# A change to a kernel

A Trainium2 kernel in raw Bass. Each change is traced through the code before it is run; then its result is given, and at the end why.

## The inputs

From the reference program:

~~~python
D_MODEL = 1024
BATCH = 1
SEQ = 512
DEPTH = 1
DEC_BATCH = 8
DEC_SEQ = 8
PAST_LEN = 1024
PAGE_SIZE = 128
GLA_HEADS = 4
GLA_DK = 64
GLA_DV = 128
GLA_GATE_RANK = 16
GLA_TAU = 16.0
GLA_CHUNK = 64
NSA_HEADS = 8
NSA_KV_HEADS = 2
NSA_GROUP = NSA_HEADS // NSA_KV_HEADS
NSA_HD = 64
CMP_LEN = 32
CMP_STRIDE = 16
SEL_BLOCK = 64
N_SEL = 8
WINDOW = 512
NSA_QBLOCK = 128
N_EXPERTS = 32
TOP_K = 4
D_EXPERT = 1024
SWIGLU_LIMIT = 7.0
SWIGLU_ALPHA = 1.702
MOE_BLOCK = 128
RMS_EPS = 1e-6
NEG_INF = -1e30
FORCE_SCORE = 1e4
GLA_QK_WIDTH = GLA_HEADS * GLA_DK
GLA_WIDTH = GLA_HEADS * GLA_DV
NSA_WIDTH = NSA_HEADS * NSA_HD
NSA_KV_WIDTH = 2 * NSA_KV_HEADS * NSA_HD
IN_SPLITS = (GLA_QK_WIDTH, GLA_QK_WIDTH, GLA_WIDTH, GLA_WIDTH, GLA_GATE_RANK,
             NSA_WIDTH, NSA_KV_WIDTH, NSA_KV_WIDTH, NSA_KV_WIDTH, 3 * NSA_HEADS)
D_IN = sum(IN_SPLITS)
MIX_WIDTH = GLA_WIDTH + NSA_WIDTH
kernel_name = "hymba_gla_nsa_moe_adaln_step"
~~~

The reference program's inputs, by name, type and shape:

~~~text
x_prompt: float32 [1, 512, 1024]
x_sample: float32 [8, 8, 1024]
c_prompt: float32 [1, 1024]
c_sample: float32 [8, 1024]
cache_cmp: float32 [1, 80, 128, 2, 2, 64]
cache_sel: float32 [1, 80, 128, 2, 2, 64]
state_win: float32 [1, 8, 512, 2, 2, 64]
state_gla: float32 [1, 8, 4, 64, 128]
page_table: int32 [8, 8]
w_ada: float32 [1, 1024, 6144]
b_ada: float32 [1, 6144]
g_mix: float32 [1, 1024]
g_ffn: float32 [1, 1024]
w_in: float32 [1, 1024, 2856]
w_a2: float32 [1, 16, 256]
b_a: float32 [1, 256]
g_gla: float32 [1, 128]
phi_pe: float32 [1, 2, 32, 64]
phi_w: float32 [1, 2, 2048, 64]
w_out: float32 [1, 1024, 1024]
w_router: float32 [1, 1024, 32]
b_router: float32 [1, 32]
w_gate: float32 [1, 32, 1024, 1024]
b_gate: float32 [1, 32, 1024]
w_up: float32 [1, 32, 1024, 1024]
b_up: float32 [1, 32, 1024]
w_down: float32 [1, 32, 1024, 1024]
b_down: float32 [1, 32, 1024]
g_final: float32 [1024]
~~~

## The kernel

This version passes the check below. Parts that the changes do not touch are left out, as marked.

~~~python
from contextlib import ExitStack
import numpy as np
import concourse.bass as bass
from concourse import mybir
F32 = mybir.dt.float32
F32R = mybir.dt.float32r
BF16 = mybir.dt.bfloat16
I32 = mybir.dt.int32
U32 = mybir.dt.uint32
ALU = mybir.AluOpType
ACT = mybir.ActivationFunctionType
AX = mybir.AxisListType
P = 128
D = 1024
# ... lines 15 to 18 left out
TILES = [(t * P, P) for t in range(SEQ // P)] + [(SEQ, NSEQ * TS)]
NT = len(TILES)
# ... lines 21 to 24 left out
NE, TOPK, DE = 32, 4, 1024
# ... lines 26 to 44 left out
def constants():
# ... lines 46 to 62 left out
    put("eps", np.full((P, 1), EPS, np.float32))
    put("one", np.ones((P, 1), np.float32))
# ... lines 65 to 86 left out
        self.arena = ctx.enter_context(nc.sbuf_tensor("arena", [P, ARENA], F32))
# ... lines 88 to 90 left out
    def sem(self, name, carry=False):
        s = self.nc.alloc_semaphore(name=name)
        (self.carried if carry else self.sems).append(s)
        return s
# ... lines 95 to 108 left out
    def __init__(self, core, at, end, tensor=None):
# ... lines 110 to 115 left out
def linker(engine, sem, count=None):
    count = [0] if count is None else count
    def link(ins):
        count[0] += 1
        ins.then_inc(sem, 1)
        engine.wait_ge(sem, count[0])
# ... lines 122 to 125 left out
def project(core):
# ... lines 127 to 136 left out
    hTh, hTl = (core.named(name, own.at + i * KT * NTOK, KT * NTOK).rearrange("p (k n) -> p k n", k=KT)
                for i, name in enumerate(("hT_high", "hT_low")))
# ... lines 139 to 142 left out
    shiftT, scaleT = (core.named(name, own.at + i * KT * 9, KT * 9).rearrange("p (k n) -> p k n", k=KT)
                      for i, name in enumerate(("shift_columns", "scale_columns")))
    own.take(2 * KT * 9)
    gT, stat = own.take(KT), own.take(2 * NT)
    pr = core.proj_flat
    c9, cexp, junk = pr[0:9, 0:D], pr[0:9, D:2 * D], pr[:, 2 * D:3 * D]
    hT = core.named("hT_full", core.pf + 3 * D, KT * NTOK).rearrange("p (k n) -> p k n", k=KT)
    low0 = [core.named(f"first_low{i}", core.pf + at, 4 * CW).rearrange("p (k n) -> p k n", k=4)
            for i, at in enumerate((ST * DIN - 4 * CW, NT * DIN - 4 * CW))]
# ... lines 152 to 165 left out
    s_const, s_c, s_x, s_b, s_g = (core.sem(n) for n in ("const_in", "c_in", "x_in", "b_ada_in", "g_mix_in"))
# ... lines 167 to 181 left out
    s_dve, s_act = core.sem("dve_p1"), core.sem("act_p1")
    core.s_const = s_const
    core.mod_d = nc.dram_tensor("modulation", [9, 6 * D], F32).ap()
    core.s_modout = core.sem("mod_out", carry=True)
    def loads_of(c):
        return c // 3 + (0 if c % 3 == 0 else 1)
    with nc.Block() as block:
        @block.sync
        def _(sp):
# ... lines 191 to 206 left out
            for t, (t0, n) in enumerate(TILES):
                src = io["x_prompt"][0, t0:t0 + n, :] if t < ST else io["x_sample"].rearrange("b t d -> (b t) d")
                sp.dma_start(x[0:n, t, :], src).then_inc(s_x, 16)
# ... lines 210 to 243 left out
        def _(act):
            link = linker(act, s_act)
            act.wait_ge(s_c, 32)
            act.activation(cexp, c9, ACT.Exp, scale=-1.0).then_inc(s_cexp, 1)
            act.wait_ge(s_x, 16 * NT)
            act.wait_ge(s_one, 1)
            for t, (t0, n) in enumerate(TILES):
                link(act.activation(junk[0:n, :], x[0:n, t, :], ACT.Square, accum_out=stat[0:n, t:t + 1]))
            act.wait_ge(s_const, 16)
            link(act.activation(stat[:, NT:2 * NT], stat[:, 0:NT], ACT.Ln, scale=1.0 / D, bias=core.const("eps")))
            act.activation(stat[:, NT:2 * NT], stat[:, NT:2 * NT], ACT.Exp, scale=-0.5).then_inc(s_rstd, 1)
            for t, (t0, n) in enumerate(TILES):
                act.wait_ge(s_xT, t + 1)
                act.activation(hT[:, 0:4, t0:t0 + n], x_banks(t)[:, 0], ACT.Copy).then_inc(s_xTa, 1)
            def round_weights(c):
# ... lines 259 to 261 left out
                act.activation(whigh_flat[c % 2].bitcast(F32R), wflat[c % 3], ACT.Copy).then_inc(s_wh, 1)
            act.wait_ge(s_piece, 1)
            for kt in range(KT):
                if kt % (KT // 2) == 0:
                    act.wait_ge(s_first[kt // (KT // 2)], 16)
                act.activation(whigh[0][:, kt, :].bitcast(F32R), wchunk[0][:, kt, :], ACT.Copy).then_inc(s_wh0, 1)
            for kt in range(KT):
                act.wait_ge(s_full, kt + 1)
                act.activation(hTh[:, kt, 0:SEQ].bitcast(F32R), hT[:, kt, 0:SEQ], ACT.Copy).then_inc(s_hh, 1)
            round_weights(1)
            def lower(n):
                c = ORDER[n]
                act.wait_ge(s_sp, n + 1)
                act.activation(proj[0:64, ST, c * CW:c * CW + HC], ps[0:64, n % 2, 0:HC], ACT.Copy).then_inc(s_spa, 1)
            lower(0)
            for i in range(STEPS):
# ... lines 278 to 280 left out
                if i % 2 == 0:
                    act.wait_ge(s_pj, i + 1)
                    act.activation(proj[0:TILES[t][1], t, c * CW:(c + 1) * CW], ps[0:TILES[t][1], 4 + i % 4, 0:CW],
                                   ACT.Copy).then_inc(s_pja, 1)
# ... lines 285 to 287 left out
        def _(dve):
            link = linker(dve, s_dve)
            dve.memset(stat, 1.0).then_inc(s_one, 1)
# ... lines 291 to 302 left out
            for t, (t0, n) in enumerate(TILES):
                if t >= 2:
                    dve.wait_ge(s_xT, t - 1)
                dve.tensor_scalar(tmp[0:n, t % 2, :], x[0:n, t, :], stat[0:n, NT + t:NT + t + 1], None, ALU.mult
# ... lines 307 to 373 left out
        def _(pe):
# ... lines 375 to 441 left out
            def product(c, t, kt):
                t0, n = TILES[t]
                for j, (h, w) in enumerate(terms(c, kt)):
# ... lines 445 to 474 left out
def gla(core):
# ... lines 476 to 498 left out
    s_out = core.s_state_out = core.sem("state_out", carry=True)
# ... lines 500 to 504 left out
    s_atp, s_att, s_u, s_s, s_o = (core.sem(n) for n in ("att_ps", "att_ready", "upd_ps", "state_ready", "o_ps"))
    s_kb, s_ub, s_dec, s_sb = (core.sem(n) for n in ("kb_ready", "updb_ps", "stateb_decayed", "stateb_ready"))
    s_osb, s_sq, s_ssq, s_er, s_gate = (core.sem(n) for n in ("o_copied", "o_squared", "o_sumsq", "r_sigmoid", "gate_ready"))
    s_dve, s_act = core.sem("dve_p2"), core.sem("act_p2")
    core.s_kvout = core.sem("kv_stored", carry=True)
    core.n_kvout = 0
# ... lines 511 to 535 left out
    with nc.Block() as block:
        @block.sync
        def _(sp):
            sp.dma_start(wa2[0:GRANK, :], io["w_a2"].rearrange("a r n -> (a r) n")).then_inc(s_wa, 16)
            with nc.allow_non_contiguous_dma(reason="256 biases, one per partition"):
# ... lines 541 to 572 left out
            sp.dma_start(io["out_5"].rearrange("a b (j e) d v -> (a b e d) j v", e=2), end_state).then_inc(s_out, 16)
            sp.wait_ge(s_sb, 2)
            sp.dma_start(io["out_9"].rearrange("a b (j e) d v -> (a e d) (b j) v", e=2),
                         ss.rearrange("p b j v -> p (b j) v")).then_inc(s_out, 16)
# ... lines 577 to 588 left out
        def _(pe):
            for t, (t0, n) in enumerate(TILES):
                at = ps[0:GRANK, 6, t0:t0 + n] if t < ST else ps[0:GRANK, 7, 0:n]
                pe.transpose(at, proj[0:n, t, C_GA:C_GA + GRANK], ident[0:n, 0:n]).then_inc(s_ga, 1)
            def features(t):
# ... lines 594 to 603 left out
                for i, c in enumerate((C_KS, C_KW, C_GQ, C_GQ + P)):
# ... lines 605 to 646 left out
            def outputs(t):
                pe.wait_ge(s_s, 2 * t + 1)
                for j in range(2):
                    for e in range(2):
                        for i, r in enumerate(half):
                            pe.matmul(out_at(t, e)[r, j, :], att[:, e, t, j, r], v_of(t, slice(0, P), 2 * j + e),
                                      start=True, stop=(2 * t + i == 0))
                    for i, r in enumerate(half):
# ... lines 655 to 659 left out
                if t % 2 == 1:
                    last.then_inc(s_o, 1)
# ... lines 662 to 688 left out
            last.then_inc(s_o, 1)
# ... lines 690 to 707 left out
        def _(act):
            link = linker(act, s_act)
            def move_queries(t):
                t0, n = TILES[t]
                act.wait_ge(s_ft, 2 * t + 1)
                for h in range(KVH):
                    for e in range(2):
                        act.activation(*queries(2 * (t % 2), t0, n, h, e), ACT.Copy).then_inc(s_fa, 1)
# ... lines 716 to 720 left out
            link(act.activation(e1, e1, ACT.Exp, scale=-1.0))
            act.activation(e1, e1, ACT.Ln, bias=core.const("one")).then_inc(s_l, 1)
# ... lines 723 to 726 left out
            act.activation(e1, cum, ACT.Exp, scale=g16).then_inc(s_e1, 1)
            act.wait_ge(s_df, 1)
            act.activation(kend, kend, ACT.Exp, scale=g16).then_inc(s_ke, 1)
            act.activation(e2, cum, ACT.Exp, scale=-g16).then_inc(s_e, 1)
            act.activation(dec[:, :, 0:8], cum[:, :, CHUNK - 1:SEQ:CHUNK], ACT.Exp, scale=g16)
            act.activation(dec[:, :, 8:16], cum[:, :, SEQ + TS - 1:NTOK:TS], ACT.Exp, scale=g16).then_inc(s_e, 1)
# ... lines 733 to 735 left out
            act.activation(kt[0:64, ST, :], kt_at(ST), ACT.Copy).then_inc(s_kt, 1)
            for p in range(2):
                act.wait_ge(s_ktp, p + 2)
                act.activation(kt[:, 2 * p:2 * p + 2, :].rearrange("p t n -> p (t n)"), ps[:, 6 + p, :], ACT.Copy).then_inc(s_kt, 1)
            act.wait_ge(s_kt, 1)
            for b in range(NSEQ):
                last = act.activation(kb[0:64, b, :], kt[0:64, ST, :], ACT.Copy, scale=core.const("seq_of")[0:64, b:b + 1])
            last.then_inc(s_kb, 1)
            act.wait_ge(s_o, 1)
            for e in range(2):
                act.activation(mix[0:64, ST, 0:512].rearrange("p (j e v) -> p e j v", j=2, e=2)[:, e], out_at(ST, e),
                               ACT.Copy).then_inc(s_osb, 1)
            for p in range(2):
                act.wait_ge(s_o, p + 2)
                for e in range(2):
                    dst = mix[:, 2 * p:2 * p + 2, 0:512].rearrange("p t (j e v) -> p e t j v", j=2, e=2)[:, e]
                    act.activation(dst, ps[:, 2 + 2 * p + e, :].rearrange("p (t j v) -> p t j v", t=2, j=2),
                                   ACT.Copy).then_inc(s_osb, 1)
        @block.vector
        def _(dve):
# ... lines 756 to 862 left out
            dve.wait_ge(s_o, 1)
# ... lines 864 to 880 left out
    core.phi = own.take(2 * GAPS * P).rearrange("p (c l n) -> p c l n", c=2, l=GAPS)
    early = own.take(SLOTS // 2 * 512).rearrange("p (u n) -> p u n", u=SLOTS // 2)
    core.pages = [early[:, i, :] for i in range(SLOTS // 2)]
    core.pe_in = own.take(P)
    core.page_no = own.take(64).bitcast(I32)
    core.r4 = own.take(2 * GH * NT).rearrange("p (a t h) -> p a t h", a=2, t=NT)
    core.s_phi, core.s_pageno = (core.sem(n, carry=True) for n in ("phi_in", "page_numbers_in"))
    core.s_page = [[core.sem(f"page_in{i}_{u}", carry=True) for u in range(2)] for i in range(SLOTS)]
# ... lines 889 to 895 left out
def compress(core):
# ... lines 897 to 900 left out
    core.kc = own.take((NSEQ + 1) * NB).rearrange("p (s n) -> p s n", n=NB)
    core.vc = own.take((NSEQ + 1) * P).rearrange("p (s n) -> p s n", n=P)
    kc, vc = core.kc, core.vc
    core.z_att = own.at
    phi, pe_in = core.phi, core.pe_in
    late = own.take(SLOTS // 2 * 512).rearrange("p (u n) -> p u n", u=SLOTS // 2)
    core.pages = pages = core.pages + [late[:, i, :] for i in range(SLOTS // 2)]
# ... lines 908 to 917 left out
    number = {x: n for n, x in enumerate(ROUNDS)}
# ... lines 919 to 942 left out
    s_norm, s_sq, s_ssq, s_ln, s_rs = (core.sem(n) for n in ("gla_normed", "gla_squared", "gla_sumsq", "gla_log", "gla_rstd"))
    r4, mix = core.r4, core.mix
    sq = own.take(2 * 512).rearrange("p (t d) -> p t d", t=2)
    with nc.Block() as block:
# ... lines 947 to 1009 left out
        def _(act):
            def copy(o, s):
                return act.activation(o, s, ACT.Copy)
            def move_half(half):
                n = subs(half)
                for g in range(4):
# ... lines 1016 to 1020 left out
                    act.activation(part[to, c, 0:n], ps[of, 4 + g, 0:n], ACT.Copy).then_inc(s_part, 1)
            def finish(half):
                for c, dst in enumerate((kc, vT)):
# ... lines 1024 to 1029 left out
                    act.activation(out, blocks, ACT.Identity, bias=pe_bias).then_inc(s_vt if c else s_kc, 1)
                    if half == 0:
                        act.activation(dst[:, NSEQ, 0:NCMP_P], whole[:, 0, c, SUB_P:SUB_P + NCMP_P], ACT.Identity,
                                       bias=pe_bias).then_inc(s_vt if c else s_kc, 1)
            for n in range(0, FIRST, 2):
                evacuate(act, n, copy).then_inc(s_tra, 1)
                if n == 6:
                    rs = r4[:, 1].rearrange("p t h -> p (t h)")
                    act.wait_ge(s_ssq, 1)
                    act.activation(rs, r4[:, 0].rearrange("p t h -> p (t h)"), ACT.Ln, scale=1.0 / DV, bias=core.const("eps")
                                   ).then_inc(s_ln, 1)
                    act.wait_ge(s_ln, 1)
                    act.activation(rs, rs, ACT.Exp, scale=-0.5).then_inc(s_rs, 1)
# ... lines 1043 to 1051 left out
        def _(dve):
# ... lines 1053 to 1067 left out
            for n in range(1, FIRST, 2):
# ... lines 1069 to 1075 left out
                if n >= 9:
                    if n == 9:
                        dve.wait_ge(s_rs, 1)
# ... lines 1079 to 1088 left out
    core.z_past = core.z1 - 4 * PAST // PAGE * 256 - 64
    top = Stack(core, core.z_past, core.z1)
    core.table = top.take(64).bitcast(I32)
    core.sel = top.take(4 * PAST // PAGE * 256).rearrange("p (u k n) -> p u k n", u=4, k=PAST // PAGE)
    core.win = core.proj[:, 0:ST, 0:SEQ // P * 256].rearrange("p u (k n) -> p u k n", k=SEQ // P)
    core.s_table = core.sem("table2_in", carry=True)
    more = core.feat.rearrange("p i n -> p (i n)")[:, GQF * NTOK:GQF * NTOK + 2 * SEQ // P * 256]
    core.more_win = more.rearrange("p (u k n) -> p u k n", u=2, k=SEQ // P)
    core.s_sel = [core.sem(f"sel_in{i}", carry=True) for i in range(HELD)]
    core.s_win = [core.sem(f"old_win_in{i}", carry=True) for i in range(HELD)]
# ... lines 1099 to 1109 left out
def load_past(core, eng, b, pages):
    cache = core.io["cache_sel"].rearrange("a n t c h d -> (a n) t (c h d)")
    old_win = core.io["state_win"].rearrange("a b (k p) c h d -> (a b) p k (c h d)", p=P)
    for k, page in enumerate(pages):
# ... lines 1114 to 1116 left out
def prompt_attention(core):
# ... lines 1118 to 1121 left out
    core.gates = own.take(NT * 24).rearrange("p (t n) -> p t n", t=NT)
    core.identb = own.take(P // 2).bitcast(BF16)
    core.maskb = own.take((P + 256 + 8 + 8 * NCMP_P) // 2).bitcast(BF16)
    core.z_samp = own.at
# ... lines 1126 to 1138 left out
    SC = HD ** -0.5
# ... lines 1140 to 1146 left out
    s_o, s_oc, s_back, s_ou = (core.sem(n) for n in ("poT_ps", "poT_copied", "po_ps", "po_used"))
# ... lines 1148 to 1150 left out
    def moved(eng, k):
# ... lines 1152 to 1154 left out
        else:
            eng.wait_ge(s_ptd, 3 * u + (0, 1, 3).index(r) + 1)
# ... lines 1157 to 1163 left out
    with nc.Block() as block:
# ... lines 1165 to 1180 left out
        def _(act):
            def copy(o, s):
                return act.activation(o, s, ACT.Copy)
            act.activation(gates[:, 0:ST, :], proj[:, 0:ST, C_NG:C_NG + 24], ACT.Exp, scale=-1.0)
            act.activation(gates[0:64, ST, :], proj[0:64, ST, C_NG:C_NG + 24], ACT.Exp, scale=-1.0).then_inc(s_ge, 1)
            def exp_cmp(u):
                act.wait_ge(s_mc, u + 1)
                for h in range(KVH):
                    last = act.activation(pc[:, u % 2, h, :], ps[:, BACK, CMP + h * NCMP_P:CMP + (h + 1) * NCMP_P], ACT.Exp,
                                          scale=SC, bias=mx[:, u % 2, h:h + 1], accum_out=su[:, u % 2, h:h + 1])
                last.then_inc(s_pc, 1)
            def exps(u, b):
                nk = keys_of(u)
                act.wait_ge(s_m[b], u + 1)
                for h in range(KVH):
                    i = 2 + 2 * b + h
                    last = act.activation(pp[:, u % 2, b, h, 0:nk], ps[:, 2 * b + h, 0:nk], ACT.Exp, scale=SC,
                                          bias=mx[:, u % 2, i:i + 1], accum_out=su[:, u % 2, i:i + 1])
                last.then_inc(s_p[b], 1)
            def copy_out(u):
                act.wait_ge(s_o, u + 1)
# ... lines 1202 to 1288 left out
        def _(pe):
# ... lines 1290 to 1332 left out
            def values(u):
# ... lines 1334 to 1349 left out
                last.then_inc(s_o, 1)
# ... lines 1351 to 1375 left out
def sample_attention(core):
# ... lines 1377 to 1385 left out
    NU, SC = NSEQ // 2, HD ** -0.5
# ... lines 1387 to 1400 left out
    core.nsa_d = nsa_d = nc.dram_tensor("nsa_rows", [KVH, GRP, NSEQ, TS, HD], F32).ap()
# ... lines 1402 to 1410 left out
    number = {x: n for n, x in enumerate(rounds)}
# ... lines 1412 to 1418 left out
    core.s_rout = s_rout = [core.sem(f"res_out{u}", carry=True) for u in range(2)]
# ... lines 1420 to 1434 left out
    with nc.Block() as block:
# ... lines 1436 to 1464 left out
        def _(act):
            def copy(o, s):
                return act.activation(o, s, ACT.Copy)
# ... lines 1468 to 1477 left out
            def exps(i):
                act.wait_ge(s_mw, i + 1)
                w, s = ws[i % 2], ss[i % 2]
                act.activation(w, w, ACT.Exp, scale=SC, bias=mx[:, i, 1:2], accum_out=su[:, i, 1:2]).then_inc(s_ew, 1)
                act.wait_ge(s_ms, i + 1)
                act.activation(s, s, ACT.Exp, scale=SC, bias=mx[:, i, 0:1], accum_out=su[:, i, 0:1]).then_inc(s_es, 1)
# ... lines 1484 to 1487 left out
            for i in range(NU):
                last = act.activation(pc[:, i, 0:NCMP_S], ps[:, O, CMP + i * NCMP_S:CMP + (i + 1) * NCMP_S], ACT.Exp, scale=SC,
                                      bias=mxc[:, i:i + 1], accum_out=suc[:, i:i + 1])
# ... lines 1491 to 1585 left out
        def _(pe):
# ... lines 1587 to 1621 left out
            def turn_weights(i):
                for r in range(4):
# ... lines 1624 to 1635 left out
                    for k, src in enumerate(srcs):
                        last = pe.transpose(ps[0:src.shape[1], T0 + n % 3, k * P:(k + 1) * P], src, ident)
                    last.then_inc(s_tr, 1)
            def values(i):
# ... lines 1640 to 1642 left out
                def group(br, terms):
                    for k, (w, v) in enumerate(terms):
# ... lines 1645 to 1650 left out
                group(0, [(pT[0:NCMP_S, 10], [vc[0:NCMP_S, 2 * i + s, :] for s in two])])
                group(1, [(pT[:, k], [past_page(core, 2 * i + s, k)[:, P:256] for s in two]) for k in range(NP)]
                      + [(pT[0:64, 8], [proj[0:64, ST, C_KS + P:C_KS + 256] for s in two])])
                group(2, [(pT[:, 12 + k], [past_window(core, 2 * i + s)[:, k, P:256] for s in two]) for k in range(NWT)]
# ... lines 1655 to 1660 left out
            for i in range(NU):
                for b, slot in enumerate((KSF, KWF)):
# ... lines 1663 to 1685 left out
    core.xg = own.take(D)
    core.row_of, core.weight_of = own.take(NSLOT).bitcast(I32), own.take(NSLOT)
    core.tokens, core.none = own.take(1).bitcast(I32), own.take(1).bitcast(I32)
    core.blocks = own.take(NSLOT + 5).bitcast(I32)
    core.eye, core.unit = own.take(P), own.take(1)
    core.s_xg = core.sem("rows_gathered", carry=True)
# ... lines 1692 to 1709 left out
    pool.indirect_dma_start(core.xg, None, core.h2_d, bass.IndirectOffsetOnAxis(ap=core.tokens.bitcast(U32), axis=0),
                            bounds_check=NTOK - 1, oob_is_err=False).then_inc(core.s_xg, 16)
def output_and_router(core):
# ... lines 1713 to 1716 left out
    core.gate2 = own.take(2 * D).rearrange("p (w n) -> p w n", w=2)
    core.z_moe = own.at
# ... lines 1719 to 1721 left out
    core.w, core.mats, core.s_w = expert_weights(core)
    late = Stack(core, core.z_late, ARENA - N_SPLIT)
    core.at_row = at_row = late.take(NT * TOPK * P).rearrange("p (t j r) -> p t j r", t=NT, j=TOPK)
    core.at_over = at_over = late.take(NT * TOPK * 2 * OVER).rearrange("p (t j w k) -> p t j w k", t=NT, j=TOPK, w=2)
    core.tabf = late.take(NSLOT)
    core.oh = oh = late.take(NT * TOPK * NE).rearrange("p (t j e) -> p t j e", t=NT, j=TOPK)
    core.starts = late.take(NT * TOPK * NE).rearrange("p (t j e) -> p t j e", t=NT, j=TOPK)
    core.wn, core.over, core.one4, core.first, core.oidx = (
        late.take(NT * TOPK).rearrange("p (t j) -> p t j", t=NT) for _ in range(5))
    core.ostart, core.token, core.slots = late.take(NE), late.take(NT), late.take(OVER)
# ... lines 1732 to 1735 left out
    gffn, br, junk = own.take(D), own.take(NE), own.take(D)
# ... lines 1737 to 1740 left out
    stat = own.take(2 * NT)
# ... lines 1742 to 1768 left out
    begin = [gffn, junk, h2[:, 1, :], gffn, h2[:, 0, :]]
    core.h2_d = nc.dram_tensor("h2_rows", [NTOK, D], F32).ap()
    core.ffn_d = nc.dram_tensor("ffn_rows", [NTOK, D], F32).ap()
    core.bias_d = nc.dram_tensor("bias_parts", [NE, D // BQ, 3, 2, BQ], BF16).ap()
    (s_w, s_wo, s_b, s_rt, s_exps, s_exd, s_mt, s_mta, s_mtd, s_yp, s_res, s_rs, s_h, s_hd, s_hd1, s_htp, s_ht, s_lp,
# ... lines 1774 to 1778 left out
    s_dve, s_act, s_pool = core.sem("dve_p6"), core.sem("act_p6"), core.sem("pool_p6")
    s_x, s_first = [core.sem(f"x_again_in{t}") for t in range(NT)], core.sem("first_rows_ready")
# ... lines 1781 to 1789 left out
    core.s_begun = core.sem("begin_out", carry=True)
    with nc.Block() as block:
        @block.sync
        def _(sp):
# ... lines 1794 to 1801 left out
            def load_x(t):
                t0, n = TILES[t]
                src = io["x_prompt"][0, t0:t0 + n, :] if t < ST else io["x_sample"].rearrange("b t d -> (b t) d")
                sp.dma_start(x[0:n, t, :], src).then_inc(s_x[t], 16)
# ... lines 1806 to 1821 left out
            for i, name in enumerate(("b_gate", "b_up")):
# ... lines 1823 to 1827 left out
            for t, (t0, n) in enumerate(TILES):
# ... lines 1829 to 1869 left out
        def _(pe):
# ... lines 1871 to 1916 left out
            def ranks(t):
# ... lines 1918 to 1927 left out
                for i, (w, q) in enumerate(terms):
# ... lines 1929 to 1985 left out
        def _(act):
            link = linker(act, s_act)
            for t, (t0, n) in enumerate(TILES):
                act.wait_ge(s_mt, t + 1)
                act.activation(mixT[:, 0:4, t0:t0 + n], ps[:, 2 * (t % 2), 0:4 * n].rearrange("p (k n) -> p k n", k=4),
                               ACT.Copy).then_inc(s_mta, 1)
            def preload():
                link(act.activation(dummy, core.const("one"), ACT.Ln))
            def rows_T(t):
                n = TILES[t][1]
                act.wait_ge(s_htp, t + 1)
                act.activation(h2T[:, :, 0:n].rearrange("p (a k) n -> p a k n", a=2),
                               ps[:, 0:2, 0:4 * n].rearrange("p a (k n) -> p a k n", k=4), ACT.Copy).then_inc(s_ht, 1)
            def weights(t):
                n = TILES[t][1]
                act.wait_ge(s_nv, t + 1)
                act.activation(wt[0:n, t, :], v8[0:n, t, 0:TOPK], ACT.Exp, bias=nv0[0:n, t:t + 1],
                               accum_out=wsum[0:n, t:t + 1]).then_inc(s_ew, 1)
            preload()
            for t, (t0, n) in enumerate(TILES):
                if t == ST:
                    act.wait_ge(s_yp, NT)
                    act.activation(junk[0:n, 512:1024], ps[64:64 + n, 4, :], ACT.Copy).then_inc(s_upper, 1)
# ... lines 2009 to 2011 left out
                link(act.activation(junk[0:n, :], x[0:n, t, :], ACT.Square, accum_out=stat[0:n, t:t + 1]))
                link(act.activation(stat[0:n, NT + t:NT + t + 1], stat[0:n, t:t + 1], ACT.Ln,
                                    scale=1.0 / D, bias=core.const("eps")[0:n, :]))
                act.activation(stat[0:n, NT + t:NT + t + 1], stat[0:n, NT + t:NT + t + 1], ACT.Exp,
                               scale=-0.5).then_inc(s_rs, 1)
                if t >= 1:
                    weights(t - 1)
                if t == 2:
                    act.wait_ge(s_bd, 48)
                    act.activation(bsplit[0:THREE, :].bitcast(F32R), bdown[0:THREE, :], ACT.Copy).then_inc(s_bs, 1)
                if t < NT - 1:
                    preload()
            def copy_shares(t0, n, src, count):
                act.wait_ge(s_expwT, count)
                act.activation(expwT[0:THREE, t0:t0 + n].bitcast(F32R), src, ACT.Copy).then_inc(s_expwa, 1)
            def begin_read(t):
# ... lines 2028 to 2036 left out
                act.activation(begin[t][0:n, :], ps[0:n, bank:bank + 2, :].rearrange("p b n -> p (b n)"),
                               ACT.Copy).then_inc(s_bga, 1)
# ... lines 2039 to 2047 left out
        def _(dve):
            link = linker(dve, s_dve)
            link(dve.memset(ones, 1.0))
            dve.tensor_copy(beforeb, core.const("before"))
            dve.tensor_copy(onesb, bcast(core.const("one")[:, 0], 1, P)).then_inc(s_wb, 1)
            dve.tensor_copy(ek[:, 0:NE], core.const("iota_e"))
            dve.tensor_copy(core.eye, ident)
            dve.tensor_copy(core.unit, core.const("one"))
# ... lines 2056 to 2065 left out
            for t, (t0, n) in enumerate(TILES):
# ... lines 2067 to 2116 left out
            for t, (t0, n) in enumerate(TILES):
# ... lines 2118 to 2127 left out
                if who:
                    dve.tensor_tensor(hh[:, 0:512], ps[0:n, 4, :], ex[0:n, who, 0, 0:512], ALU.mult)
                    dve.wait_ge(s_upper, 1)
                    link(dve.tensor_tensor(hh[:, 512:1024], junk[0:n, 512:1024], ex[0:n, who, 0, 512:1024], ALU.mult))
# ... lines 2132 to 2134 left out
                dve.wait_ge(s_x[t], 16)
# ... lines 2136 to 2141 left out
                dve.wait_ge(s_rs, t + 1)
                link(dve.scalar_tensor_tensor(hh, x[0:n, t, :], stat[0:n, NT + t:NT + t + 1], ex[0:n, who, 2, :],
# ... lines 2144 to 2171 left out
            one = slice(0, 1)
            link(dve.tensor_tensor(cmpk[one], bcast(oend[one, :], 1, OVER), bcast(core.const("iota_k")[one, 0:OVER], 2, NE),
                                   ALU.is_le))
            link(dve.tensor_reduce(ek[one, NE:NSLOT], cmpk[one], AX.X, ALU.add))
            link(dve.tensor_scalar(ek[one, NE:NSLOT], ek[one, NE:NSLOT], float(NE - 1), None, ALU.min))
            for i in range(5):
                link(dve.tensor_scalar(ek[one, NSLOT + i:NSLOT + i + 1], oend[one, NE - 1:NE], float(NE - i), None, ALU.add))
            dve.tensor_copy(core.blocks[one, :], ek[one, :])
# ... lines 2180 to 2187 left out
    core.moe = Stack(core, 0, words, core.named("expert_buffers", core.z_moe, words))
    w = core.moe.take(LANDING * QK * D).rearrange("p (s k n) -> p s k n", s=LANDING, k=QK)
    core.moe.end = LANDING * QK * D + 5 * D
    core.z_late = core.z_moe + core.moe.end
# ... lines 2192 to 2198 left out
def experts(core):
# ... lines 2200 to 2205 left out
    xh, xl, ah, al = (split[:, n_split - (4 - i) * KT * P:n_split - (3 - i) * KT * P] for i in range(4))
    at = [core.z_moe + core.moe.at]
    def own(name, words):
        start = at[0]
        at[0] += (words + 7) // 8 * 8
        assert at[0] <= core.z_late
        return core.named(name, start, words)[:, 0:words]
    ident, one = core.eye, core.unit
    w, s_w = core.w, core.s_w
    bias = own("block_biases", 512 // 2).bitcast(BF16)
    ones = own("bias_ones", P // 2).bitcast(BF16)
    xg, tokens, none = core.xg, core.tokens, core.none
    sums = [own(f"wait_taken{i}", 1) for i in range(2)]
    row_out, weight_out = own("block_rows", 1).bitcast(I32), own("block_weights", 1)
    g, u, s, y = (own(name, D) for name in ("gates", "ups", "sigmoids", "weighed"))
    GB, UB, DB, TB = 0, 2, 4, 6
    s_bias = [core.sem(f"bias_in{i}") for i in range(2)]
    s_high, s_rest, s_used = (core.sem(n) for n in ("quarters_rounded", "quarters_split", "quarters_used"))
    s_xg = core.s_xg
    s_ones, s_rowo, s_xtp, s_xh, s_xt = (core.sem(n) for n in (
        "ones_ready", "weights_taken", "xT_ps", "xT_rounded", "xT_split"))
    s_g, s_u, s_sig, s_a, s_atp, s_ah, s_at = (core.sem(n) for n in (
        "gate_read", "up_read", "sigmoid", "act_ready", "aT_ps", "aT_rounded", "aT_split"))
    s_y, s_yo, s_t = core.sem("down_read"), core.sem("rows_added"), core.sem("swiglu_part")
    s_tok = core.sem("tokens_taken")
    s_ob, s_tab, s_dve = core.sem("overflow_ps"), core.sem("overflow_table"), core.sem("dve_p7")
    s_over = core.sem("overflow_placed")
    dve_count = [0]
    x, gate2, iota, eps = core.x, core.gate2, core.const("iota_p"), core.const("eps")
    f = Stack(core, core.z_late, ARENA - N_SPLIT).take(NT * D).rearrange("p (t d) -> p t d", t=NT)
# ... lines 2236 to 2247 stand in the diff
    def first_of(prev):
        return 8 + 12 * prev
    def landed(j, prev):
        quarter = j + (0 if prev is None else 8)
        number = j if prev is None else first_of(prev) + j
        return w[:, quarter % LANDING], quarter, number
    def used_blocks(eng, n=4):
        return [eng.value_load(blocks[0:1, NSLOT + i:NSLOT + i + 1], min_val=NE - i, max_val=NSLOT - i)
                for i in range(n)]
    with nc.Block() as block:
        @block.sync
        def _(sp):
            def expert(k):
                return sp.value_load(blocks[0:1, bass.ds(k, 1)], min_val=0, max_val=NE - 1)
            def biases(m, e, used):
                if used is not None:
                    sp.wait_ge(s_used, used)
                for c in range(2):
                    r0 = bias_row(m, c)
                    sp.dma_start(bias[r0:r0 + 3, :].rearrange("a (q n) -> a q n", q=2),
                                 core.bias_d[bass.ds(e, 1), 2 * c:2 * c + 2, :, m, :].rearrange("e q a n -> (e a) q n")
                                 ).then_inc(s_bias[m], 16)
            def quarters(m, e, prev, c):
                for q in range(4):
                    sp.wait_ge(s_rest, 12 * prev + c + q + 9 - LANDING)
                    load_quarter(core, sp, e, m, q, (8 + c + q) % LANDING)
            e = expert(0)
            biases(0, e, None)
            biases(1, e, None)
            for q in range(2, 4):
                sp.wait_ge(s_rest, q - 1)
                load_quarter(core, sp, e, 1, q, q - 2)
            def step(k, prev):
                free = 1 if is_zero(prev) else 12 * prev
                e = expert(k)
                biases(0, e, free)
                biases(1, e, free)
                quarters(0, e, prev, 0)
                e = expert(k)
                quarters(1, e, prev, 4)
                e = expert(prev)
                quarters(2, e, prev, 8)
            nb, nb1 = used_blocks(sp, 2)
            step(1, 0)
            with sp.Fori(2, nb) as k:
                step(k, k - 1)
            e = expert(nb1)
            quarters(2, e, nb1, 0)
            sp.wait_ge(s_yo, 16 * nb1)
            for t in FINAL:
                t0, n = TILES[t]
# ... lines 2299 to 2307 stand in the diff
        @block.gpsimd
        def _(pool):
            nb, nb1, nb2, nb3 = used_blocks(pool)
            def take_waits(sem, n):
                if not is_zero(n):
                    pool.wait_ge(sem, n)
                pool.tensor_tensor(sums[s_sum.index(sem)], one, one, ALU.add).then_inc(sem, 1)
            def gather(k):
                pool.wait_ge(s_xg, 16 * k)
                pool.tensor_tensor(tokens, core.row_of[:, bass.ds(k, 1)], none, ALU.add).then_inc(s_tok, 1)
                pool.wait_ge(s_tok, k)
                pool.wait_ge(s_xtp, k)
                take_waits(s_sum[0], k - 1)
                gather_rows(core, pool)
            def take_row(n, done):
                if not is_zero(done):
                    pool.wait_ge(s_yo, 16 * done)
                pool.tensor_tensor(row_out, core.row_of[:, bass.ds(done, 1)], none, ALU.add).then_inc(s_rowo, 1)
                pool.tensor_tensor(weight_out, core.weight_of[:, bass.ds(done, 1)], none.bitcast(F32), ALU.add).then_inc(s_rowo, 1)
            def add_rows(n, done):
                pool.wait_ge(s_rowo, 2 * n)
                pool.wait_ge(s_y, n)
                take_waits(s_sum[1], done)
                pool.indirect_dma_start(core.ffn_d, bass.IndirectOffsetOnAxis(ap=row_out.bitcast(U32), axis=0), y, None,
                                        bounds_check=NTOK - 1, oob_is_err=False, compute_op=ALU.add).then_inc(s_yo, 16)
            for k in range(1, 4):
                gather(k)
            take_row(1, 0)
            add_rows(1, 0)
            pool.wait_ge(s_tab, 1)
            with pool.Fori(4, nb) as k:
# ... lines 2339 to 2346 left out
        def _(pe):
            def start_with_bias(m, n, bank):
                pe.wait_ge(s_bias[m], 32 * n)
                for c in range(2):
                    r0 = bias_row(m, c)
                    pe.matmul(ps[:, bank + c, :], ones[r0:r0 + 3, :], bias[r0:r0 + 3, :], start=True, stop=False)
# ... lines 2353 to 2406 left out
            def overflow():
                pe.wait_ge(s_over, 1)
                for t, (t0, n) in enumerate(TILES):
# ... lines 2410 to 2444 left out
        def _(act):
            def high_part(j, prev):
# ... lines 2447 to 2450 left out
                act.activation(high[:, j % RING_Q].bitcast(F32R), v, ACT.Copy).then_inc(s_high, 1)
            def rounded(dst, sem):
                act.activation(dst.bitcast(F32R), ps[:, TB:TB + 2, :].rearrange("p b n -> p (b n)"), ACT.Copy).then_inc(sem, 1)
# ... lines 2454 to 2459 left out
            def sigmoid(k):
# ... lines 2461 to 2463 left out
                act.activation(s, g, ACT.Sigmoid, scale=ALPHA).then_inc(s_sig, 1)
            def weigh(n, done, used):
# ... lines 2466 to 2469 left out
                act.activation(y, ps[:, DB:DB + 2, :].rearrange("p b n -> p (b n)"), ACT.Copy, scale=weight_out
                               ).then_inc(s_y, 1)
            high_part(0, None)
            rows_T(0)
            for j in range(1, 6):
                high_part(j, None)
            nb, nb1, nb2, _ = used_blocks(act)
            high_part(6, None)
            sigmoid(0)
            high_part(7, None)
            for j in range(2):
                high_part(j, 0)
            rows_T(1)
            for j in range(2, 4):
                high_part(j, 0)
            def step(k, prev, last=False):
                for j in range(4, 8):
                    high_part(j, prev)
                sigmoid(k)
                acts_T(k)
                for j in range(8, 12):
                    high_part(j, prev)
                if not last:
                    rows_T(k + 1)
                for j in range(3):
                    high_part(j, k)
                weigh(k, prev, first_of(prev) + 12)
                high_part(3, k)
            step(1, 0)
            with act.Fori(2, nb1) as k:
                step(k, k - 1)
            step(nb1, nb2, last=True)
            acts_T(nb)
# ... lines 2503 to 2524 stand in the diff
            def rest_part(j, prev):
                v, _, number = landed(j, prev)
                dve.wait_ge(s_high, number + 1)
                dve.tensor_tensor(rest[:, j % RING_Q].bitcast(F32R), v, high[:, j % RING_Q], ALU.subtract).then_inc(s_rest, 1)
            def rest_T(hi, lo, sem, n, out):
                dve.wait_ge(sem, n)
                dve.tensor_tensor(lo.bitcast(F32R), ps[:, TB:TB + 2, :].rearrange("p b n -> p (b n)"), hi, ALU.subtract).then_inc(out, 1)
            def read_gate(k, used):
                dve.wait_ge(s_used, used)
                if is_zero(k):
                    dve.wait_ge(core.s_begun, 16 * ST)
                else:
                    dve.wait_ge(s_a, k)
                dve.tensor_scalar(g, ps[:, GB:GB + 2, :].rearrange("p b n -> p (b n)"), LIMIT, None, ALU.min).then_inc(s_g, 1)
            def read_up(k, used):
                dve.wait_ge(s_used, used)
                if not is_zero(k):
                    dve.wait_ge(s_atp, k)
                dve.tensor_scalar(u, ps[:, UB:UB + 2, :].rearrange("p b n -> p (b n)"), -LIMIT, LIMIT, ALU.max, ALU.min
                                  ).then_inc(s_u, 1)
            def activate(k):
                dve.wait_ge(s_u, k + 1)
                dve.scalar_tensor_tensor(u, u, 1.0, g, ALU.add, ALU.mult).then_inc(s_t, 1)
                dve.wait_ge(s_t, k + 1)
                dve.wait_ge(s_sig, k + 1)
                dve.tensor_tensor(u, u, s, ALU.mult).then_inc(s_a, 1)
            rest_part(0, None)
            rest_T(xh, xl, s_xh, 1, s_xt)
            for j in range(1, 6):
                rest_part(j, None)
# ... lines 2555 to 2569 left out
                    rest_part(j, prev)
                read_gate(k, at + 4)
                if is_zero(prev):
                    dve.wait_ge(s_ob, 1)
                    write_table(core, dve, linker(dve, s_dve, dve_count), NE, NSLOT, DB).then_inc(s_tab, 1)
                rest_part(7, prev)
                rest_T(ah, al, s_ah, k, s_at)
                for j in range(8, 11):
                    rest_part(j, prev)
                read_up(k, at + 8)
                activate(k)
                rest_part(11, prev)
                if not last:
                    rest_T(xh, xl, s_xh, k + 2, s_xt)
                for j in range(4):
                    rest_part(j, k)
            step(1, 0)
            with dve.Fori(2, nb1) as k:
                step(k, k - 1)
            step(nb1, nb2, last=True)
            rest_T(ah, al, s_ah, nb, s_at)
            link = linker(dve, s_dve, dve_count)
            def fold(t):
                n = TILES[t][1]
                dve.wait_ge(s_f[t], 16)
                link(dve.tensor_tensor(f[0:n, t, :], f[0:n, t, :], gate2[0:n, int(t == ST), :], ALU.mult))
                dve.tensor_tensor(x[0:n, t, :], x[0:n, t, :], f[0:n, t, :], ALU.add).then_inc(s_part, 1)
            dve.wait_ge(s_rowo, 2 * nb)
            link(dve.tensor_copy(rowf, row_out))
            for t, (t0, n) in enumerate(TILES):
# ... lines 2600 to 2610 stand in the diff
                dve.scalar_tensor_tensor(f[0:n, t, :], x[0:n, t, :], stat[0:n, NT + t:NT + t + 1], gfin[0:n, :],
                                         ALU.mult, ALU.mult).then_inc(s_o, 1)
            for i, t in enumerate(FINAL):
                n = TILES[t][1]
                added = ps[0:n, BANK[t]:BANK[t] + 2, :].rearrange("p b n -> p (b n)")
                dve.wait_ge(s_last, i + 1)
                if t == ST:
                    dve.tensor_tensor(f[0:n, t, :], added, gate2[0:n, 1, :], ALU.mult).then_inc(s_read, 1)
                    dve.wait_ge(s_read, 1)
# ... lines 2620 to 2626 stand in the diff
INPUTS = ["x_prompt", "x_sample", "c_prompt", "c_sample", "cache_cmp", "cache_sel", "state_win", "state_gla",
          "page_table", "w_ada", "b_ada", "g_mix", "g_ffn", "w_in", "w_a2", "b_a", "g_gla", "phi_pe", "phi_w", "w_out",
          "w_router", "b_router", "w_gate", "b_gate", "w_up", "b_up", "w_down", "b_down", "g_final"]
KV = (2, KVH, HD)
OUTPUTS = [(1, SEQ, D), (NSEQ, TS, D), (1, 1, SEQ) + KV, (1, 1, SEQ) + KV, (1, 1, SEQ) + KV, (1, 1, GH, DK, DV),
           (1, NSEQ, TS) + KV, (1, NSEQ, TS) + KV, (1, NSEQ, SEQ) + KV, (1, NSEQ, GH, DK, DV)]
ZONE = ARENA - 22464 - NT * D - NF * NTOK
def build(nc, io, stages=None):
    with ExitStack() as ctx:
        core = Core(nc, ctx, io)
        core.x = core.take(NT * D).rearrange("p (t d) -> p t d", t=NT)
        core.mod = core.take(3 * 512).rearrange("p (b n) -> p b n", b=3)
        core.z_consts = core.top
        core.consts = core.take(N_CONST_A + N_CONST_B)
        core.pf = core.top
        core.proj_flat = core.take(NT * DIN)
        core.proj = core.proj_flat.rearrange("p (t n) -> p t n", t=NT)
        core.z0, core.z1 = core.top, core.top + ZONE
        mixed = Stack(core, core.z1, ARENA)
        core.mix = mixed.take(NT * D).rearrange("p (t d) -> p t d", t=NT)
        core.feat = mixed.take(NF * NTOK).rearrange("p (i n) -> p i n", i=NF)
        for stage in stages or STAGES:
            stage(core)
            core.stage_done()
def kernel(**inputs):
    import concourse.bacc as bacc
    from concourse.bass_utils import run_bass_kernel_spmd
    nc = bacc.Bacc("TRN2", target_bir_lowering=False, num_devices=1)
    arrays, io = {}, {}
    for name in INPUTS:
# ... lines 2657 to 2661 left out
    for i, shape in enumerate(OUTPUTS):
# ... lines 2663 to 2666 left out
~~~

## The check

Each version is built for the chip and then run in the instruction-level simulator with its race detector on. The run must end, and the outputs must be finite and agree with the reference within bounds. A version can fail by a data race, a semaphore race, a deadlock, NaN or inf, wrong values, a read of memory that it has not written, or a refusal by the build. The simulator fills memory that was never written with NaN and refuses most reads of bytes that still belong to an earlier tile. The race detector takes semaphore waits and drains, with what follows from them, as order. Queue order serves between TensorE's matmuls and transposes, except in the row-tile case below; on another engine it does not order a compute instruction's write after an earlier compute instruction's read, whatever the distance. It also counts as data races, when nothing orders them, two engines on one PSUM bank and 32-partition quadrant, reads included; two matmuls from different row tiles of one tiling mode into one bank and quadrant; and two Pool instructions in which different Q7 cores both read or both write the same 16 partitions, the cores being counted from each operand's start partition. A wait on an engine's compute instruction covers its earlier compute instructions. Most reads of SBUF or PSUM bytes last written under another tensor's name are refused, padding included.

## Change 1, to the kernel above

~~~diff
--- before.py
+++ after.py
@@ -2236,12 +2236,14 @@
     gfin, hot, junk, yg = xg, g[:, 0:NTOK], s, u
     stat, row, rowf, rowt = own("final_stat", 2 * NT), own("ln_before", 1), own("last_rows", 1), own("last_rows_by_tile", NT)
     FINAL = [ST] + list(range(ST))
-    GROUPS = [FINAL[0:3], FINAL[3:]]
+    BY_ACT = FINAL[0:2]
     BANK = {ST: GB, 0: UB, 1: TB, 2: DB, 3: GB}
     s_f = [core.sem(f"sums_in{t}") for t in range(NT)]
     s_gf, s_part, s_hot, s_yg, s_last, s_read = (core.sem(n) for n in (
         "g_final_in", "x_without_last", "last_rows_marked", "last_rows_gated", "last_rows_ps", "last_rows_read"))
-    s_x, s_rs, s_o, s_out, s_act = (core.sem(n) for n in ("x_final", "rstd3_ready", "out_ready", "out_stored", "act_p7"))
+    s_x, s_ln, s_rs, s_o, s_out, s_act = (core.sem(n) for n in (
+        "x_final", "mean_log", "rstd3_ready", "out_ready", "out_stored", "act_p7"))
+    s_gained, s_oa = core.sem("x_times_gain"), core.sem("out_by_act")
     s_sum = [core.sem("gather_allowed"), core.sem("add_allowed")]
     def bias_row(m, c):
         return 64 * m + 32 * c
@@ -2299,9 +2301,9 @@
                 sp.dma_start(f[0:n, t, :], core.ffn_d[t0:t0 + n, :]).then_inc(s_f[t], 16)
             sp.wait_ge(s_xtp, nb)
             sp.dma_start(gfin, io["g_final"].unsqueeze(0).to_broadcast([P, D])).then_inc(s_gf, 16)
-            for i, t in enumerate(FINAL):
+            for i, t in enumerate((FINAL[4], FINAL[0], FINAL[3], FINAL[1], FINAL[2])):
                 t0, n = TILES[t]
-                sp.wait_ge(s_o, i + 1)
+                sp.wait_ge(s_oa if t in BY_ACT else s_o, i // 2 + 1)
                 dst = io["out_0"][0, t0:t0 + n, :] if t < ST else io["out_1"].rearrange("b t d -> (b t) d")
                 sp.dma_start(dst, f[0:n, t, :]).then_inc(s_out, 16)
             sp.wait_ge(s_out, 16 * NT)
@@ -2503,22 +2505,22 @@
             weigh(nb, nb1, first_of(nb1) + 4)
             link = linker(act, s_act)
             link(act.activation(row, one, ACT.Ln))
-            for i, group in enumerate(GROUPS):
-                for t in group:
-                    n = TILES[t][1]
-                    act.wait_ge(s_x, FINAL.index(t) + 1)
-                    link(act.activation(junk[0:n, :], x[0:n, t, :], ACT.Square, accum_out=stat[0:n, t:t + 1]))
-                for t in group:
-                    n = TILES[t][1]
-                    last = act.activation(stat[0:n, NT + t:NT + t + 1], stat[0:n, t:t + 1], ACT.Ln, scale=1.0 / D,
-                                          bias=eps[0:n, :])
-                link(last)
-                for t in group:
-                    n = TILES[t][1]
-                    act.activation(stat[0:n, NT + t:NT + t + 1], stat[0:n, NT + t:NT + t + 1], ACT.Exp, scale=-0.5
-                                   ).then_inc(s_rs, 1)
-                if i == 0:
-                    link(act.activation(row, one, ACT.Ln))
+            for i, t in enumerate(FINAL):
+                n = TILES[t][1]
+                act.wait_ge(s_x, i + 1)
+                link(act.activation(junk[0:n, :], x[0:n, t, :], ACT.Square, accum_out=stat[0:n, t:t + 1]))
+                act.activation(stat[0:n, NT + t:NT + t + 1], stat[0:n, t:t + 1], ACT.Ln, scale=1.0 / D,
+                               bias=eps[0:n, :]).then_inc(s_ln, 1)
+            act.wait_ge(s_ln, NT)
+            for t in reversed(FINAL):
+                n = TILES[t][1]
+                act.activation(stat[0:n, NT + t:NT + t + 1], stat[0:n, NT + t:NT + t + 1], ACT.Exp, scale=-0.5
+                               ).then_inc(s_rs, 1)
+            act.wait_ge(s_rs, NT)
+            for i, t in enumerate(BY_ACT):
+                n = TILES[t][1]
+                act.wait_ge(s_gained, i + 1)
+                act.activation(f[0:n, t, :], f[0:n, t, :], ACT.Copy, scale=stat[0:n, NT + t:NT + t + 1]).then_inc(s_oa, 1)
         @block.vector
         def _(dve):
             dve.memset(ones, 1.0).then_inc(s_ones, 1)
@@ -2600,11 +2602,12 @@
                 link(dve.tensor_scalar(rowt[:, t:t + 1], rowf, float(-t0), None, ALU.add))
                 dve.tensor_scalar(hot[:, t0:t0 + n], iota[:, 0:n], rowt[:, t:t + 1], None, ALU.is_equal
                                   ).then_inc(s_hot, 1)
-            for t in FINAL[:-1]:
+            for t in FINAL[:-2]:
                 fold(t)
             dve.wait_ge(s_y, nb)
             dve.tensor_tensor(yg, y, gate2[:, 0, :], ALU.mult).then_inc(s_yg, 1)
-            fold(FINAL[-1])
+            for t in FINAL[-2:]:
+                fold(t)
             dve.wait_ge(s_part, NT)
             def finish(t):
                 n = TILES[t][1]
@@ -2620,7 +2623,11 @@
                     added = f[0:n, t, :]
                 dve.tensor_tensor(x[0:n, t, :], x[0:n, t, :], added, ALU.add).then_inc(s_x, 1)
             dve.wait_ge(s_gf, 16)
-            for i, t in enumerate(FINAL):
+            dve.wait_ge(s_x, NT)
+            for t in BY_ACT:
+                n = TILES[t][1]
+                dve.tensor_tensor(f[0:n, t, :], x[0:n, t, :], gfin[0:n, :], ALU.mult).then_inc(s_gained, 1)
+            for i, t in enumerate(reversed(FINAL[2:])):
                 dve.wait_ge(s_rs, i + 1)
                 finish(t)
 STAGES = [project, gla, compress, prompt_attention, sample_attention, output_and_router, experts]
~~~

### Trace

1. Hunks in order.
   - Setup: `GROUPS` goes and `BY_ACT = FINAL[0:2]` comes. With `FINAL` = [4,0,1,2,3], `BY_ACT` = [4,0]. New semaphores are `s_ln`, `s_gained` and `s_oa`. No buffer is added.
   - Sync: output stores run in the order 3,4,2,0,1, waiting on `s_o` or `s_oa` at `i // 2 + 1`.
   - ScalarE: Square and Ln run per tile, then all Exp in reverse order, then two in-place Copies on `f`. The buffers are `junk`, `stat` and `f`.
   - VectorE folds: `yg` is written after three folds instead of four.
   - VectorE end: wait `s_x` for 5, two products `x * gfin` into `f`, then `finish` for 3,2,1.

2. Store waits, run by hand.
   - i=0: t=3, not in `BY_ACT`, `s_o>=1`.
   - i=1: t=4, `s_oa>=1`.
   - i=2: t=2, `s_o>=2`.
   - i=3: t=0, `s_oa>=2`.
   - i=4: t=1, `s_o>=3`.
   
   VectorE finishes `reversed([1,2,3])` = 3,2,1, so the `s_o` values 1,2,3 belong to tiles 3,2,1. ScalarE copies 4 then 0, so the `s_oa` values 1,2 belong to 4,0. Each store waits for its own tile. Five stores give 80, and the closing wait is `16 * NT` = 80.

3. Does `s_rs` still name the right tile? The Exp order `reversed(FINAL)` is 3,2,1,0,4. VectorE waits `s_rs` at 1,2,3 before finishing 3,2,1. The values match. ScalarE's own Copies need tiles 4 and 0, increments 5 and 4, and `act.wait_ge(s_rs, NT)` requires all five.

4. `stat` inside ScalarE.
   - Square accumulates into `stat[:, t]` and is linked, so the Ln that reads it starts after completion.
   - Each Ln writes `stat[:, NT+t]` and increments `s_ln`. The removed `link(last)` had guarded Ln before Exp. `act.wait_ge(s_ln, NT)` with five increments replaces it, ahead of the first Exp.
   - Exp to Copy's scale operand: the Trainium skill's Vector engine page warns that a ScalarE accumulator result used as the next op's `scale` is read stale without a wait. Here the scale is an Exp result, with the `s_rs` wait between.
   - The removed second `link` on `row` was only a table preload. The first still stands, and its target is not read in the changed lines.

5. `junk` is written by successive Squares. Each Square is linked before the next instruction, so the overwrites are ordered. `junk` is `s`, whose last VectorE reader is `activate`. The first Square waits `s_x>=1`, which VectorE raises after its later `s_part` wait, and a wait on an engine's compute instruction covers its earlier compute instructions.

6. `s_x` on the ScalarE side: i=0 waits 1 for tile 4, i=2 waits 3 for tile 1, and i=4 waits 5 for tile 3. VectorE increments it over the same `enumerate(FINAL)`, once per tile. The counts agree.

7. The product `f[t] = x[t] * gfin` for t=4 and 0.
   - Reading `x`: the adds raise `s_x`, and `dve.wait_ge(s_x, NT)` makes VectorE wait for all five. Without that line this would be a same-engine read-after-write.
   - Overwriting `f[4]`: the add with `added = f[0:n, t, :]` reads it and raises `s_x`, so it is covered.
   - Overwriting `f[0]`: its last reader is the second instruction of `fold(0)`, counted by `s_part`. `dve.wait_ge(s_part, NT)` precedes this.
   - Reading `gfin`: loaded by DMA, with `dve.wait_ge(s_gf, 16)` just before.
   - ScalarE's Square may read `x` at the same time; both are SBUF reads, and these two do not conflict with each other.

8. Could `finish` for 3,2,1 overtake old readers of `f`? Those tiles' folds are covered by `s_part`, and their last adds read PSUM and write `x`, covered by `s_x`. `finish` writes `f[t]` of tiles 3,2,1, while ScalarE's Copies touch `f` of 4 and 0 only. The tile regions are disjoint.

9. In-place Copy. ScalarE waits `s_gained` at 1 for tile 4 and 2 for tile 0, matching VectorE's `for t in BY_ACT`. It then writes `f[t]`, and no later VectorE instruction touches that tile. Sync reads it only after `s_oa`. A Copy with a per-partition scale is already used in `weigh` (`scale=weight_out`), both operands are fp32 in SBUF, and the scale slice has the same `0:n` partitions, 64 for tile 4.

10. Is there a circle? VectorE raises both `s_gained` before its first `s_rs` wait. ScalarE raises all `s_rs` before its first `s_gained` wait, needing only `s_x`. VectorE's `s_x` wait needs its own adds, which need `s_last` from TensorE. TensorE needs `s_hot`, `s_yg` and, for the reused GB bank, presumably `s_read`. None of the visible chain depends on the new increments. No cycle forms.

11. Moved `yg`. Folds 4,0,1 run first, then `dve.wait_ge(s_y, nb)` and `yg` into `u`, then folds 2,3. `fold` touches `f`, `x`, `gate2`, `s_f[t]` and `s_part`; it neither reads `u` or `y` nor touches PSUM. So TensorE starting earlier conflicts with no fold. `u`'s older TensorE readers precede the down product that `s_y = nb` stands for. `s_part` still reaches 5: 3 then 2. The TensorE lines that consume `s_yg` are left out. The move removes only the completion of `fold(2)` from what `s_yg` carries, and nothing in that fold is a TensorE operand in the printed lines.

12. PSUM. The new instructions at the end are all SBUF to SBUF. The adds keep their order and their banks GB, UB, TB, DB, GB, with `s_read` still raised for tile 4. The bank pattern is unchanged by the diff.

13. Initialised bytes and names. `stat[0:n, ...]` is written by Square and Ln before any read, `f[0:n, t]` by the DMA of the sums before its fold. Every name stays the same; `gfin` is `xg` as before. For tile 4 only 64 rows are written, scaled and stored. The new semaphore strings repeat none that is printed, and three more are few against the 256 on the core, of which some are reserved, though the total is not visible. A hidden use of `GROUPS` cannot be excluded, but no printed line has one.

14. Values. Tiles 4 and 0 become `(x * g) * rstd` instead of `(x * rstd) * g`, a rounding-level difference. Exp(-0.5·Ln(mean+eps)) is unchanged. Ln and Exp are no longer alternated in groups, which alters only table loads.

15. Weighing. No fault was found. The riskiest new access is VectorE's product over `f[4]` and freshly added `x`, closed by `dve.wait_ge(s_x, NT)`. Next is ScalarE's in-place Copy, closed by `s_gained` and `s_rs`. The forecast is a pass, with small doubt left for unseen TensorE lines.

Verdict before the run: it passes the check (chance of passing: 93 in 100).

### Result

The version passed the check. It also gave the right result on a Trainium2 chip.

## Why change 1 passed

A near version failed with a data race:

~~~text
RaceCondition: Single-core race (core 0)
READ(arena) without proper synchronization with prior op WRITE(arena) which is DVE instruction #1335, but this READ is only synchronized with DVE instructions through #1334.
Prior Instruction I-10176 : DVE TensorTensor wait:S[last_rows_read]>=1 out=[dt.float32@arena_set+4096:[[53200, 64], [1, 1024]]] in=[dt.float32@arena_set+4096:[[53200, 64], [1, 1024]], dt.float32@arena_set+31656:[[53200, 64], [1, 1024]]] op=AluOpType.add  update:S[x_final]++1
[cut]
~~~

From that version to this one:

~~~diff
--- before.py
+++ after.py
@@ -2624,4 +2624,5 @@
                 dve.tensor_tensor(x[0:n, t, :], x[0:n, t, :], added, ALU.add).then_inc(s_x, 1)
             dve.wait_ge(s_gf, 16)
+            dve.wait_ge(s_x, NT)
             for t in BY_ACT:
                 n = TILES[t][1]
~~~

The change moves a VectorE read of `x` ahead of any `s_rs` wait. In the passing kernel every final product sat in `finish(t)`, behind `dve.wait_ge(s_rs, i + 1)`. ScalarE raised `s_rs` only after waiting on `s_x`, so that wait also covered the VectorE adds. The new product `dve.tensor_tensor(f[0:n, t, :], x[0:n, t, :], gfin[0:n, :], ALU.mult)` has no such cover, and `dve.wait_ge(s_gf, 16)` covers only the gain's DMA.

`dve.wait_ge(s_x, NT)` closes it: five adds raise `s_x` to 5, so all five writes of `x` have landed.

The near version lacks only that line. Its message names the prior write as the TensorTensor add that waits `last_rows_read` and raises `x_final`. Its output starts at 4096 = 4 * 1024 on 64 partitions, which is `x` of tile 4. The reader's text is cut; it is likely the product for tile 4, the first of `BY_ACT`. Synchronisation reached only #1334, the add being #1335.

The deciding rule, that the race detector does not take queue order as making this VectorE read-after-write safe, comes from the message. The Trainium skill's Vector engine page reports stale reads between consecutive ops and says that one intervening VectorE op removes them. Here the adds of the four other tiles stand between the add and the product of tile 4, so the page does not show that the chip would read stale data at this distance. The same wait also covers the add's read of `f[4]` before the product overwrites it.

The trace in hindsight. Step 7 decided it: it took the read of `x` and named `dve.wait_ge(s_x, NT)` as the line without which a same-engine read-after-write would remain. The near version's message confirms exactly that. Steps 2, 3 and 6 recount correctly: stores 3, 4, 2, 0, 1; `s_oa` for tiles 4, 0; `s_o` for 3, 2, 1. Step 10 guessed at TensorE's wait on `s_read` ("presumably"), and step 11 rested on left-out TensorE lines that consume `s_yg`; the pass settles both for the check. Step 13's doubt about a hidden use of `GROUPS` is settled too, since the version built and ran. The chip's correct result was reported separately from the simulator's.

To carry over. When a same-engine consumer is moved ahead of a wait on another engine's semaphore, check whether that wait also covered the consumer's own-engine producers, and find the wait that now does, as `dve.wait_ge(s_x, NT)` does here.
